# A change to a kernel

A Trainium2 kernel in Tile for eight cores. Each change is traced through the code before it is run; then its result is given, and at the end why.

## The inputs

From the reference program:

~~~python
D_MODEL = 1024
BATCH = 1
SEQ = 512
DEPTH = 2
N_MIXERS = 2
N_A_LAYERS = (DEPTH + 1) // 2
N_B_LAYERS = DEPTH // 2
RMS_EPS = 1e-6
NEG_INF = -1e30
A_GROUPS = ((128, 1), (512, 4), (2048, 16))
A_N_GROUPS = len(A_GROUPS)
A_HEADS = 16
A_HEAD_DIM = D_MODEL // A_HEADS
A_WIDTH = A_HEADS * A_HEAD_DIM
A_IN_WIDTH = A_N_GROUPS * 3 * A_WIDTH
ROPE_THETA = 10000.0
B_HEADS = 4
B_KEY_DIM = D_MODEL // 2 // B_HEADS
B_VAL_DIM = D_MODEL // B_HEADS
B_QK_WIDTH = B_HEADS * B_KEY_DIM
B_V_WIDTH = B_HEADS * B_VAL_DIM
B_GATE_RANK = 16
B_GATE_TAU = 16.0
B_CHUNK = 64
B_IN_WIDTH = 2 * B_QK_WIDTH + 2 * B_V_WIDTH + 2 * B_GATE_RANK
FFN_HIDDEN = -(-8 * D_MODEL // (3 * 256)) * 256
kernel_name = "hybrid_dilated_attn_gla_encoder"
_drawn_inputs = setup_float32
def setup_float32(seed: int = 0) -> dict:
    key = jax.random.key(0)
    ks = jax.random.split(key, 16)
    def nrm(k, shape, scale):
        return jax.random.normal(k, shape, jnp.float32) * scale
    return {
        "x": nrm(ks[0], (BATCH, SEQ, D_MODEL), 1.0),
        "attn_norm": 1.0 + nrm(ks[1], (DEPTH, D_MODEL), 0.02),
        "ffn_norm": 1.0 + nrm(ks[2], (DEPTH, D_MODEL), 0.02),
        "a_w_in": nrm(ks[3], (N_A_LAYERS, D_MODEL, A_IN_WIDTH), D_MODEL ** -0.5),
        "a_q_norm": 1.0 + nrm(ks[4], (N_A_LAYERS, A_N_GROUPS, A_HEAD_DIM), 0.02),
        "a_k_norm": 1.0 + nrm(ks[5], (N_A_LAYERS, A_N_GROUPS, A_HEAD_DIM), 0.02),
        "a_w_out": nrm(ks[6], (N_A_LAYERS, A_WIDTH, D_MODEL), A_WIDTH ** -0.5),
        "b_w_in": nrm(ks[7], (N_B_LAYERS, D_MODEL, B_IN_WIDTH), D_MODEL ** -0.5),
        "b_w_gate_f": nrm(ks[8], (N_B_LAYERS, B_GATE_RANK, B_QK_WIDTH), B_GATE_RANK ** -0.5),
        "b_gate_bias_f": nrm(ks[9], (N_B_LAYERS, B_QK_WIDTH), 0.1),
        "b_w_gate_b": nrm(ks[10], (N_B_LAYERS, B_GATE_RANK, B_QK_WIDTH), B_GATE_RANK ** -0.5),
        "b_gate_bias_b": nrm(ks[11], (N_B_LAYERS, B_QK_WIDTH), 0.1),
        "b_out_norm": 1.0 + nrm(ks[12], (N_B_LAYERS, B_HEADS, B_VAL_DIM), 0.02),
        "b_w_out": nrm(ks[13], (N_B_LAYERS, B_V_WIDTH, D_MODEL), B_V_WIDTH ** -0.5),
        "ffn_w_gate_up": nrm(ks[14], (DEPTH, D_MODEL, 2 * FFN_HIDDEN), D_MODEL ** -0.5),
        "ffn_w_down": nrm(ks[15], (DEPTH, FFN_HIDDEN, D_MODEL), FFN_HIDDEN ** -0.5),
    }
def setup_float32(seed=0):
    import zlib
    import numpy as np
    out = dict(_drawn_inputs(seed))
    spreads = {}
    factors = {'a_q_norm': 8.0,
     'a_k_norm': 8.0,
     'b_gate_bias_f': 3.728,
     'b_gate_bias_b': 3.617,
     'b_out_norm': 5.823}
    for name, (base, spread) in spreads.items():
        noise = np.random.default_rng([zlib.crc32(name.encode()), seed]).standard_normal(out[name].shape)
        drawn = base * np.exp(spread * noise) if base else spread * noise
        out[name] = __import__('jax').numpy.asarray(drawn.astype(out[name].dtype))
    for name, factor in factors.items():
        out[name] = (out[name] * factor).astype(out[name].dtype)
    return out
def setup_inputs():
    return {k: jnp.asarray(v).astype(jnp.bfloat16) for k, v in setup_float32(0).items()}
~~~

## The kernel

This version passes the check below. Parts that the changes do not touch are left out, as marked.

~~~python
import math
from contextlib import ExitStack
import ml_dtypes
import numpy as np
from concourse import bass, mybir
BF = mybir.dt.bfloat16
F16 = mybir.dt.float16
F32 = mybir.dt.float32
I32 = mybir.dt.int32
U16 = mybir.dt.uint16
AF = mybir.ActivationFunctionType
OP = mybir.AluOpType
AX = mybir.AxisListType
GROUPS = [list(range(8))]
ALL = ("core_a", "core_b", "hbm")
EPS = 1e-6
H = 352
def input_shard_spec():
    return {
        "ffn_norm": (None, ALL),
        "a_w_out": (None, None, ALL),
        "b_w_gate_f": (None, None, ("core_a", "core_b")),
        "b_gate_bias_f": (None, ("core_a", "core_b")),
        "b_w_gate_b": (None, None, ("core_a", "core_b")),
# ... lines 25 to 31 stand in the diff
    c["ident"] = np.eye(128)
    half = 32
    inv = (np.float32(10000.0) ** (-np.arange(half, dtype=np.float32) / np.float32(half))).astype(np.float32)
    ang = np.arange(512, dtype=np.float32)[None, :] * inv[:, None]
    c["cos"] = np.tile(np.cos(ang), (4, 1))
    c["sin"] = np.tile(np.sin(ang), (4, 1))
    rot = np.zeros((128, 128))
    for h in (0, 64):
        for m in range(32):
            rot[h + m + 32, h + m] = -1.0
            rot[h + m, h + m + 32] = 1.0
    c["rot"] = rot
# ... lines 44 to 50 left out
    tok = 4 * (q % 32) + q // 32
    s, t = tok[:, None], tok[None, :]
# ... lines 53 to 56 left out
    c["mt"] = np.stack([np.ones(128), tok <= 63, np.ones(128), tok >= 64], 1) / 16.0
# ... lines 58 to 62 left out
    for c_ in range(2):
        for pp in range(2):
            p = 2 * pp + row // 64
# ... lines 66 to 70 left out
            masks.append(np.concatenate([g0, g1, g2], 1))
# ... lines 72 to 75 left out
CONST1 = ("ident", "bd", "o256", "ones", "m1", "m2", "m3", "m4", "mt")
CONST5 = ("ident", "rot", "cos", "sin")
WIDTH5 = dict(ident=128, rot=128, cos=512, sin=512)
WIDTH1 = dict(ident=128, bd=128, o256=128, ones=2, m1=128, m2=128, m3=128, m4=128, mt=4)
def kernel(tc, ins, outs):
    nc = tc.nc
    out = outs[0]
    V, A, PE, SP = nc.vector, nc.scalar, nc.tensor, nc.sync
    mm = PE.matmul
# ... lines 85 to 90 left out
    with tc.sbuf_pool(name="w", bufs=1) as W, tc.sbuf_pool(name="tmp", bufs=3) as T, tc.psum_pool(name="ps", bufs=8) as P:
        pool_a = ExitStack()
        WA = pool_a.enter_context(tc.sbuf_pool(name="wa", bufs=1))
        def wt(shape, dt, name, tag=None):
            return W.tile(shape, dt, name=name, **({} if tag is None else {"tag": tag}))
        def ps(name, dt=F32):
            return P.tile([128, 512 if dt == F32 else 1024], dt, name=name, tag="ps")
        def tmp(shape, dt, name, bufs=None):
            if bufs is None:
                size = shape[1] * (4 if dt == F32 else 2)
                tag, bufs = {2048: ("t2048", 5), 1024: ("t1024", 14), 512: ("t512", 6)}.get(size, (name, 3))
                return T.tile(shape, dt, name=name, tag=tag, bufs=bufs)
            return T.tile(shape, dt, name=name, bufs=bufs)
        x = ins["x"][0]
        xt = [WA.tile([128, 1024], BF, name=f"xt{a}") for a in range(4)]
        grow = wt([14, 128], BF, "grow")
        grow2 = wt([4, 128], BF, "grow2")
        k1 = wt([128, c1.shape[1]], BF, "k1")
        k5 = WA.tile([128, 1280], F16, name="k5")
        for a in range(4):
            SP.dma_start(out=xt[a][:], in_=x[128 * a:128 * a + 128, :])
        attn_norm = ins["attn_norm"]
        A.dma_start(out=grow[0:8, :], in_=attn_norm[0].rearrange("(k p) -> k p", p=128))
        A.dma_start(out=k5[:, 0:128], in_=d5[:, 0:128])
        for i, n in enumerate(("a_q_norm", "a_k_norm")):
            for h in range(2):
                nc.gpsimd.dma_start(out=grow[8 + 3 * i:11 + 3 * i, 64 * h:64 * h + 64], in_=ins[n][0])
        SP.dma_start(out=k1[:], in_=d1[:, :])
# ... lines 119 to 121 left out
        K = {}
# ... lines 123 to 131 left out
        aw = ins["a_w_in"][0].rearrange("(k p) c -> p k c", p=128)
        order = [3 * g + i for g in range(3) for i in range(2)] + [5, 8, 2]
        wA = {}
        for n_, i in enumerate(order):
            wA[i] = WA.tile([128, 8, 128], BF, name=f"wA{i}")
            SP.dma_start(out=wA[i][:], in_=aw[:, :, bass.ds(pid * 128 + i * 1024, 128)])
            if n_ == 0:
                SP.dma_start(out=k5[:, 128:1280], in_=d5[:, 128:1280])
        k2 = WA.tile([128, 4, 512], BF, name="k2")
        SP.dma_start(out=k2[:], in_=d2[:, :].rearrange("p (a b) -> p a b", a=4))
        xo = WA.tile([128, 4, 128], BF, name="xo")
        SP.dma_start(out=xo[:], in_=x.rearrange("(j p) c -> j p c", p=4)[:, :, col])
        SP.dma_start(out=grow2[0:1, :], in_=attn_norm[1:2, col])
        SP.dma_start(out=grow2[1:3, :], in_=ins["ffn_norm"][:, :])
        SP.dma_start(out=grow2[3:4, :], in_=ins["b_out_norm"][0])
        k4 = wt([128, 256], F32, "k4")
        SP.dma_start(out=k4[:], in_=d4[:, :])
# ... lines 149 to 163 stand in the diff
        wkv = wt([128, 8, 3, 128], BF, "wkv")
        wr = wt([128, 8, 128], BF, "wr")
        wz = wt([128, 8, 32], BF, "wz")
        other = pid + 1 - 2 * (pid % 2)
        SP.dma_start(out=wz[:], in_=bw[:, :, 3072:3104])
        SP.dma_start(out=wr[:], in_=bw[:, :, bass.ds(pid * 128 + 2048, 128)])
        SP.dma_start(out=wq[:], in_=bw[:, :, bass.ds(head * 128, 128)])
        SP.dma_start(out=wkv[:, :, 0, :], in_=bw[:, :, bass.ds(head * 128 + 512, 128)])
        SP.dma_start(out=wkv[:, :, 1, :], in_=bw[:, :, bass.ds(pid * 128 + 1024, 128)])
        SP.dma_start(out=wkv[:, :, 2, :], in_=bw[:, :, bass.ds(other * 128 + 1024, 128)])
        wgb = wt([33, 256], BF, "wgb")
        nc.gpsimd.memset(wgb[:], 0.0)
        SP.dma_start(out=wgb[0:16, 0:128], in_=ins["b_w_gate_f"][0])
        SP.dma_start(out=wgb[16:32, 128:256], in_=ins["b_w_gate_b"][0])
        SP.dma_start(out=wgb[32:33, 0:128], in_=ins["b_gate_bias_f"][:, :])
        SP.dma_start(out=wgb[32:33, 128:256], in_=ins["b_gate_bias_b"][:, :])
        k3 = wt([128, 256], U16, "k3")
        SP.dma_start(out=k3[:], in_=d3[:, :])
        epst = wt([128, 2], F32, "epst")
        nc.gpsimd.memset(epst[:, 0:1], EPS)
# ... lines 184 to 187 left out
        ident, ident16 = K["ident"], K5["ident"]
        ev_i = [0]
        def evac(o_, i_):
            ev_i[0] += 1
            if ev_i[0] % 2:
                A.activation(o_, i_, AF.Copy)
            else:
                V.tensor_copy(o_, i_)
        cur = {}
        def open_collective(dsts):
            cur["stack"] = ExitStack()
            cur["cc"] = cur["stack"].enter_context(tc.collective(replica_groups=GROUPS, shared_outs=dsts, sems=len(dsts)))
            cur["n"] = 0
        def gather(dst, src, pat):
            cc = cur["cc"]
            sem = cc.sems[cur["n"]]
# ... lines 204 to 212 stand in the diff
        stack = ExitStack()
        stack.enter_context(ORDERED)
        A.preload_act_table_set("natural_log_exp_and_others")
        wu = tmp([128, 512], BF, "wu")
        V.memset(wu[:], 0.0)
        wup = ps("wup")
        for i in range(13):
            mm(wup[:], wu[:, 0:128], wu[:], start=True, stop=True)
        gcol = wt([128, 14], F32, "gcol")
        gcol2 = wt([128, 4], F32, "gcol2")
        hn = WA.tile([128, 8, 512], F16, name="hn")
        st = tmp([128, 12], F32, "st")
        junk = [tmp([128, 1024], BF, "junk") for _ in range(2)]
        xn = [tmp([128, 1024], F16, "xn") for _ in range(4)]
        def rstd(a):
            A.activation(st[:, 4 + a:6 + a], st[:, a:a + 2], AF.Ln, scale=1.0 / 1024, bias=epst[:, 0:1])
            A.activation(st[:, 8 + a:10 + a], st[:, 4 + a:6 + a], AF.Exp, scale=-0.5)
        V.tensor_tensor_reduce(junk[0][:], xt[0][:], xt[0][:], 1.0, 0.0, OP.mult, OP.add, st[:, 0:1])
        A.activation(junk[1][:], xt[1][:], AF.Square, accum_out=st[:, 1:2])
        rstd(0)
        A.activation(junk[1][:], xt[3][:], AF.Square, accum_out=st[:, 3:4])
        V.tensor_tensor_reduce(junk[0][:], xt[2][:], xt[2][:], 1.0, 0.0, OP.mult, OP.add, st[:, 2:3])
        rstd(2)
        gps = ps("gps", BF)
        PE.transpose(gps[:, 0:14], grow[0:14, :], ident[0:14, 0:14])
        tps = [ps("tp", F16) for _ in range(4)]
        def x_tr(a):
            V.tensor_scalar(xn[a][:], xt[a][:], st[:, 8 + a:9 + a], None, op0=OP.mult)
# ... lines 241 to 243 left out
        V.tensor_scalar(gcol[:, 8:11], gcol[:, 8:11], 0.125, None, op0=OP.mult)
        x_tr(2)
        x_tr(3)
        for half in ((0, 1), (2, 3)):
            for k in range(8):
                for a in half:
                    o = 512 * (k % 2) + 128 * a
                    PE.transpose(tps[k // 2][:, o:o + 128], xn[a][:, 128 * k:128 * k + 128], ident16)
        for k in range(8):
            src = tps[k // 2][:, 512 * (k % 2):512 * (k % 2) + 512]
            if k % 2 == 0:
                A.activation(hn[:, k, :], src, AF.Copy, scale=gcol[:, k:k + 1])
            else:
                V.tensor_scalar(hn[:, k, :], src, gcol[:, k:k + 1], None, op0=OP.mult)
# ... lines 258 to 262 left out
        def qk_mm(i):
            qps[i] = qp = ps("qp")
            for k in range(8):
                mm(qp[:], wA[i][:, k, :], hn[:, k, :], start=(k == 0), stop=(k == 7))
        def qk_tab(i):
            g, w = divmod(i, 3)
            gi = 8 + 3 * w + g
            cg = tmp([128, 512], F16, "cg")
# ... lines 271 to 274 left out
        def qk_a(i):
            sq = tmp([128, 512], BF, "sq")
# ... lines 277 to 283 left out
        def qk_b(i):
            sq, u1, u2 = u12[i]
            msp = ps("msp")
            mm(msp[:], K["bd"], sq[:], start=True, stop=True)
            rp = ps("rp")
# ... lines 289 to 291 left out
        def qk_c(i):
            g, w = divmod(i, 3)
            msp, rp = u12[i]
# ... lines 295 to 323 left out
        def v0_tile(u):
            lo, hi = max(0, 128 * u - 64), min(512, 128 * u + 64)
            po = 64 if u == 0 else 0
            vp = ps("vp")
            n = hi - lo
            for k in range(8):
                mm(vp[po:po + n, 0:128], hn[:, k, lo:hi], wA[2][:, k, :], start=(k == 0), stop=(k == 7))
            return lambda: evac(v0[po:po + n, u, :], vp[po:po + n, 0:128])
        ev = v12_tile(0)
        qk_b(qkt[5])
        qk_c(qkt[5])
        ev()
        for u in range(5):
            v0_tile(u)()
        xres = wt([128, 512], F32, "xres")
        qs = {kk: t[:].rearrange("q (j p) -> q p j", p=4) for kk, t in qk.items()}
        U = [dict(c=u // 4, pp=u // 2 % 2, h=u % 2) for u in range(8)]
        def at_score(u):
            c, pp, h = u["c"], u["pp"], u["h"]
            hs = slice(64 * h, 64 * h + 64)
            u["sc"] = sc = ps("sc")
            for i in range(4):
                p, b = 2 * pp + i // 2, 2 * c + i % 2
                mm(sc[32 * i:32 * i + 32, 0:256], qs[0, 0][hs, p, 32 * b:32 * b + 32], kpad[hs, 128 * b:128 * b + 256],
                   start=True, stop=True, skip_group_check=True)
            for g in (1, 2):
                for i in range(2):
                    mm(sc[64 * i:64 * i + 64, 128 + 128 * g:256 + 128 * g], qs[g, 0][hs, 2 * pp + i, 64 * c:64 * c + 64],
                       qs[g, 1][hs, 2 * pp + i, :], start=True, stop=True, skip_group_check=True)
        def at_max(u):
            u["nm"] = nm = tmp([128, 4], F32, "nm")
            u["ng"] = ng = tmp([128, 512], F32, "ng")
            V.tensor_tensor_reduce(ng[:], u["sc"][:], k2[:, 2 * u["c"] + u["pp"], :], -1.0, 3e38, OP.add, OP.min, nm[:, 0:1])
        def at_exp(u):
            nm = u["nm"]
            u["pe"] = pe = tmp([128, 512], F16, "pe")
            A.activation(pe[:], u["ng"][:], AF.Exp, scale=-1.0, bias=nm[:, 0:1], accum_out=nm[:, 1:2])
        def at_diag(u):
            nm = u["nm"]
            V.reciprocal(nm[:, 2:3], nm[:, 1:2])
            u["dg"] = dg = tmp([128, 128], F16, "dg")
            V.tensor_scalar(dg[:], ident16, nm[:, 2:3], None, op0=OP.mult)
        def at_pt(u):
            u["pt"] = pt = ps("pt")
            for i in range(4):
                mm(pt[:, 128 * i:128 * i + 128], u["pe"][:, 128 * i:128 * i + 128], u["dg"][:], start=True, stop=True)
            u["pts"] = pts = tmp([128, 512], F16, "pts")
            A.activation(pts[:], pt[:], AF.Copy)
        pos = {}
        def at_pv(u):
            c, pp, h = u["c"], u["pp"], u["h"]
            hs = slice(64 * h, 64 * h + 64)
            if h == 0:
                pos[c, pp] = ps("po")
            po, pts = pos[c, pp], u["pts"]
            for i in range(2):
                for g in (1, 2):
                    mm(po[hs, 64 * i:64 * i + 64], v12[:, 2 * pp + i, 128 * (g - 1) + 64 * h:128 * (g - 1) + 64 * h + 64],
                       pts[:, 128 + 128 * g + 64 * i:192 + 128 * g + 64 * i], start=(g == 1), stop=False, skip_group_check=True)
                for b in range(2):
                    o = 64 * i + 32 * b
                    for w in range(2):
# ... lines 386 to 491 stand in the diff
                at_score(U[s_])
                at_max(U[s_])
            if s_ in extra:
                vev = v12_tile(extra[s_])
            if 1 <= s_ < 9:
                at_diag(U[s_ - 1])
            if 2 <= s_ < 10:
                at_pt(U[s_ - 2])
            if s_ < 8:
                at_exp(U[s_])
            if 3 <= s_:
                at_pv(U[s_ - 3])
            if s_ in extra:
                vev()
            if s_ == 5:
                xps = ps("xps", BF)
                for p in range(4):
                    PE.transpose(xps[:, 128 * p:128 * p + 128], xo[:, p, :], ident)
                A.activation(xres[:].rearrange("q (c p j) -> q p c j", c=2, p=4), xps[:, 0:512].rearrange("q (p c j) -> q p c j", p=4, c=2), AF.Copy)
# ... lines 511 to 547 stand in the diff
        pool_a.close()
        WB = pools.enter_context(tc.sbuf_pool(name="wb", bufs=1, reuse_waits="tile"))
        class Half:
            def __init__(self, c):
                self.c = c
                self.t = {n_: WB.tile([128, 256], BF, name=f"{n_}T{c}") for n_ in "qkvx"}
                self.t["z"] = WB.tile([33, 256], BF, name=f"zT{c}")
                self.t["r"] = WB.tile([128, 256], F32, name=f"rT{c}")
                nc.gpsimd.memset(self.t["z"][32:33, :], 1.0)
                self.la = WB.tile([128, 2, 256], BF, name=f"la{c}")
                self.qt = WB.tile([128, 2, 256], BF, name=f"qt{c}")
                self.kt = WB.tile([128, 2, 256], BF, name=f"kt{c}")
                self.kv = WB.tile([128, 2, 3, 128], BF, name=f"kv{c}")
                self.ke = WB.tile([128, 2, 2, 128], BF, name=f"ke{c}")
                self.dec = WB.tile([128, 2, 2, 2], F32, name=f"dec{c}")
                self.am = WB.tile([128, 256], BF, name=f"am{c}")
# ... lines 564 to 570 stand in the diff
                    lhs, n = BW[n_]
                    for r in range(8):
                        mm(t[0:n, 256 * i:256 * i + 256], lhs(r), evb[:, self.c, r, 0:256], start=(r == 0), stop=(r == 7))
                    self.ps[n_] = t[0:n, 256 * i:256 * i + 256]
            def scale(self):
                rp = scale_b(self.dgs)
                self.rb = tmp([128, 256], F32, "rbB")
                A.activation(self.rb[:], rp[:, 0:256], AF.Copy)
            def ev(self, names):
                for n_ in names:
                    n = 32 if n_ == "z" else 128
                    V.tensor_tensor(self.t[n_][0:n, :].rearrange("q (w p j) -> q p w j", w=2, p=4),
                                    self.ps[n_].rearrange("q (p w j) -> q p w j", p=4, w=2),
                                    self.rb[0:n, :].rearrange("q (p w j) -> q p w j", p=4, w=2), op=OP.mult)
            def gates(self):
                gp = ps("gatep")
                for w in range(2):
                    mm(gp[:, 256 * w:256 * w + 256], self.t["z"][0:33, 128 * w:128 * w + 128], wgb[:], start=True, stop=True)
                ab = tmp([128, 512], F32, "ab")
                A.activation(ab[:], gp[:], AF.Abs)
                mn = tmp([128, 512], F32, "mn")
                V.tensor_scalar(mn[:], gp[:], 0.0, None, op0=OP.min)
                ex = tmp([128, 512], F32, "ex")
                A.activation(ex[:], ab[:], AF.Exp, scale=-1.0)
                l1 = tmp([128, 512], F32, "l1")
                A.activation(l1[:], ex[:], AF.Ln, bias=1.0)
                self.mn, self.l1 = mn, l1
            def gates2(self):
                V.tensor_tensor(self.la[:], self.mn[:].rearrange("q (a b) -> q a b", a=2),
                                self.l1[:].rearrange("q (a b) -> q a b", a=2), op=OP.subtract)
            def tokens(self):
                for w in range(2):
                    t = ps("kvp", BF)
                    for i, n_ in enumerate("kvx"):
                        PE.transpose(t[:, 128 * i:128 * i + 128], self.t[n_][:, 128 * w:128 * w + 128], ident)
                    V.tensor_copy(self.kv[:, w], t[:, 0:384].rearrange("q (a b) -> q a b", a=3))
            def decay(self):
                la = self.la
                bp = ps("bcum")
                for d in range(2):
                    for w in range(2):
                        o = 256 * d + 128 * w
                        mm(bp[:, o:o + 128], la[:, w, 128 * d:128 * d + 128], K["m1" if d == 0 else "m2"], start=True, stop=True)
                sp = ps("suf")
                for d in range(2):
                    for w in range(2):
                        o = 256 * d + 128 * w
                        mm(sp[:, o:o + 128], K["m3" if d == 0 else "m4"], la[:, w, 128 * d:128 * d + 128], start=True, stop=True)
                tot = ps("tot")
                for w in range(2):
                    for d in range(2):
                        o = 4 * w + 2 * d
                        mm(tot[:, o:o + 2], la[:, w, 128 * d:128 * d + 128], K["mt"][:, 2 * d:2 * d + 2], start=True, stop=True)
                self.en = en = tmp([128, 512], BF, "en")
                self.ep = ep = tmp([128, 512], BF, "ep")
                self.es = es = tmp([128, 512], BF, "es")
                A.activation(en[:], bp[:], AF.Exp, scale=-1.0)
                A.activation(ep[:], bp[:], AF.Exp, bias=epst[:, 1:2])
# ... lines 629 to 657 left out
            def out_mm(self):
                self.op = op = ps("opp")
                for e in range(2):
                    for w in range(2):
                        ws = slice(128 * w, 128 * w + 128)
                        jobs = [(self.kv[:, w, 1 + e, :], self.am[:, ws])]
                        for d in range(2):
                            if (d, 2 * self.c + w) in sx:
                                jobs.append((sx[d, 2 * self.c + w][:, 128 * e:128 * e + 128], self.qt[:, d, ws]))
                        o = 256 * e + 128 * w
                        for i, (l_, r_) in enumerate(jobs):
                            mm(op[:, o:o + 128], l_, r_, start=(i == 0), stop=(i == len(jobs) - 1))
                sq = tmp([128, 512], BF, "sq")
                A.activation(sq[:], op[:], AF.Square)
                msp = ps("omsp")
                for e in range(2):
                    mm(msp[:, 0:256], K["o256"], sq[:, 256 * e:256 * e + 256], start=(e == 0), stop=(e == 1))
                ln = tmp([128, 256], F32, "lnB")
                A.activation(ln[:], msp[:, 0:256], AF.Ln, bias=epst[:, 0:1])
                self.rq = tmp([128, 256], BF, "rqB")
                A.activation(self.rq[:], ln[:], AF.Exp, scale=-0.5)
            def out_ev(self, dst):
                V.tensor_tensor(self.sr[:], self.sr[:], self.rq[:], op=OP.mult)
                V.tensor_tensor(dst.rearrange("q (w j p) -> q w p j", w=2, p=4),
                                self.op[:, 0:256].rearrange("q (w p j) -> q w p j", w=2, p=4),
                                self.sr[:].rearrange("q (w p j) -> q w p j", w=2, p=4), op=OP.mult)
        sx = {}
        def state(name, prev, dec, kp):
            t = WB.tile([128, 256], F32, name=name)
            if prev is None:
                V.tensor_copy(t[:], kp)
            else:
                V.scalar_tensor_tensor(t[:], prev[:], dec, kp, op0=OP.mult, op1=OP.add)
            return t
        def enter(d, w, st):
            sx[d, w] = WB.tile([128, 256], BF, name=f"sx{d}{w}")
            A.activation(sx[d, w][:], st[:], AF.Copy, scale=G[w // 2].dec[:, w % 2, d, 1:2])
        G = [Half(c) for c in range(2)]
        def f1():
            A.preload_act_table_set("natural_log_exp_and_others")
            g = G[0]
            g.start()
            g.mm("zr")
            g.scale()
            g.mm("q")
            g.ev("zr")
        def f2():
            g = G[0]
            g.gates()
            g.mm("k")
        def f3():
            g, n = G
            g.ev("qk")
            g.silu_r()
            g.gates2()
            g.mm("vx")
            g.decay()
            g.ev("vx")
            g.tokens()
            g.mults()
            n.start()
# ... lines 719 to 728 stand in the diff
        n.mm("q")
        n.gates()
        n.ev("r")
        g.ends()
        n.mm("k")
        n.ev("qk")
        s1 = state("sf1", None, None, g.kvs(0, 0))
        n.silu_r()
        n.gates2()
        n.mm("vx")
        s2 = state("sf2", s1, g.dec[:, 1, 0, 0:1], g.kvs(0, 1))
        kb1 = state("kb1", None, None, g.kvs(1, 1))
        enter(0, 1, s1)
        n.decay()
        n.ev("vx")
        n.tokens()
        n.mults()
        n.ends()
        enter(0, 2, s2)
        n.intra()
        t2 = state("sb2", None, None, n.kvs(1, 1))
        enter(1, 2, t2)
        s3 = state("sf3", s2, n.dec[:, 0, 0, 0:1], n.kvs(0, 0))
# ... lines 752 to 793 stand in the diff
~~~

## The check

Each version is built for the chip and then run in the instruction-level simulator with its race detector on. The run must end, and the outputs must be finite and agree with the reference within bounds. A version can fail by a data race, a semaphore race, a deadlock, NaN or inf, wrong values, a read of memory that it has not written, or a refusal by the build. The simulator fills memory that was never written with NaN and refuses most reads of bytes that still belong to an earlier tile. Tile gives a tile its slot at its first write; tiles of one tag take their slots in the order in which the code first writes them, while other ready work may be reordered; a deadlock over slots is found when the kernel is built.

## Change 1, to the kernel above

~~~diff
--- before.py
+++ after.py
@@ -25,7 +25,7 @@
         "b_gate_bias_b": (None, ("core_a", "core_b")),
         "b_out_norm": (None, ("core_a", "core_b"), "hbm"),
         "b_w_out": (None, None, ALL),
-        "ffn_w_down": (None, ALL, None),
+        "ffn_w_down": (None, None, ALL),
     }
 def _constants():
     c = {}
@@ -149,15 +149,16 @@
         identf, onesf = k4[:, 0:128], k4[:, 128:256]
         wo = [wt([128, 8, 128], BF, f"wo{l}") for l in range(2)]
         wgu = [wt([128, 8, 2, H], BF, f"wgu{l}") for l in range(2)]
-        wd = [wt([128, 3, 1024], BF, f"wd{l}") for l in range(2)]
+        wd = [wt([128, 3, 8, 128], BF, f"wd{l}") for l in range(2)]
         def load_ffn(l):
             SP.dma_start(out=wo[l][:], in_=ins["a_w_out" if l == 0 else "b_w_out"][0].rearrange("(k p) c -> p k c", p=128))
             gu = ins["ffn_w_gate_up"][l].rearrange("(k p) c -> p k c", p=128)
             for i in range(2):
                 SP.dma_start(out=wgu[l][:, :, i, :], in_=gu[:, :, bass.ds(pid * H + i * 2816, H)])
-            dn = ins["ffn_w_down"][l]
-            SP.dma_start(out=wd[l][:, 0:2, :], in_=dn[0:256, :].rearrange("(k p) c -> p k c", p=128))
-            SP.dma_start(out=wd[l][0:96, 2, :], in_=dn[256:352, :])
+            dn = ins["ffn_w_down"][l].rearrange("(r h) c -> h r c", r=8)
+            for m in range(3):
+                n = 128 if m < 2 else 96
+                SP.dma_start(out=wd[l][0:n, m], in_=dn[128 * m:128 * m + n])
         load_ffn(0)
         bw = ins["b_w_in"][0].rearrange("(k p) c -> p k c", p=128)
         wq = wt([128, 8, 128], BF, "wq")
@@ -204,9 +205,6 @@
             cur["n"] += 1
             inc = cc.remote_dma_broadcast_einops(dst, src, remote_sem=sem, **pat)
             cc.wait_inc(sem, inc, acquire=[dst])
-        def receive_tiles(l):
-            return [(wt([128, 8, 256], BF, f"eo{l}{c}", f"eo{c}"), wt([128, 8, 260], BF, f"ev{l}{c}", f"ev{c}"),
-                     wt([128, 8, 256], BF, f"rcv{l}{c}", f"rcv{c}")) for c in range(2)]
         AG = dict(repeat="R p f -> S p R f")
         A2A = dict(rearrange="R p S f -> S p R f")
         ORDERED = tc.manual_schedule(engines={mybir.EngineType.PE, mybir.EngineType.DVE, mybir.EngineType.Activation})
@@ -386,106 +384,138 @@
                         mm(po[hs, o:o + 32], v0[:, 2 * c + b + w, 64 * h:64 * h + 64], pts[:, 128 * w + o:128 * w + o + 32],
                            start=False, stop=(b == 1 and w == 1), skip_group_check=True)
             if h == 1:
-                V.tensor_copy(oca[c][:, 128 * pp:128 * pp + 128], po[:, 0:128])
-        def stat_a(pay, hf, gain):
-            sq = tmp([128, 256], BF, "hsq")
+                o = oca[2 * c + pp]
+                V.tensor_copy(o[:], po[:, 0:128])
+                gather(CA[c].eo[pp], o[:], AG)
+        def stat_a(pay, hf, gain, n=256):
+            sq = tmp([128, n], BF, "hsq")
             V.tensor_tensor(sq[:], hf, hf, op=OP.mult)
-            A.activation(pay[:, 0:256], hf, AF.Copy, scale=gain)
+            A.activation(pay[:, 0:n], hf, AF.Copy, scale=gain)
             return sq
-        def stat_b(pay, sq):
+        def stat_b(pay, sq, n=256):
+            b = n // 128
             sp = ps("sp")
-            for s_ in range(2):
+            for s_ in range(b):
                 mm(sp[:, s_:s_ + 1], sq[:, 128 * s_:128 * s_ + 128], K["ones"][:, 0:1], start=True, stop=True)
-            V.tensor_scalar(pay[:, 256:258], sp[:, 0:2], EPS / 8, None, op0=OP.add)
-            V.scalar_tensor_tensor(pay[:, 258:260], sp[:, 0:2], EPS / 8, pay[:, 256:258], op0=OP.add, op1=OP.subtract)
-        def scale_a(ev):
-            ms = tmp([128, 2], F32, "ms")
-            V.tensor_reduce(ms[:], ev[:, :, 256:260].rearrange("p r (h s) -> p s r h", h=2), axis=AX.XY, op=OP.add)
-            y = tmp([128, 2], F32, "ny0")
+            V.tensor_scalar(pay[:, n:n + b], sp[:, 0:b], EPS / 8, None, op0=OP.add)
+            V.scalar_tensor_tensor(pay[:, n + b:n + 2 * b], sp[:, 0:b], EPS / 8, pay[:, n:n + b], op0=OP.add, op1=OP.subtract)
+        def scale_a(ev, n=256):
+            b = n // 128
+            ms = tmp([128, b], F32, "ms")
+            V.tensor_reduce(ms[:], ev[:, :, n:n + 2 * b].rearrange("p r (h s) -> p s r h", h=2), axis=AX.XY, op=OP.add)
+            y = tmp([128, b], F32, "ny0")
             V.tensor_scalar(y[:].bitcast(I32), ms[:].bitcast(I32), -0.5, 1597463007.0, op0=OP.mult, op1=OP.add)
             for c_ in (-3.0, -12.0):
-                t, z = tmp([128, 2], F32, "nt"), tmp([128, 2], F32, "ny")
-                for s_ in range(2):
+                t, z = tmp([128, b], F32, "nt"), tmp([128, b], F32, "ny")
+                for s_ in range(b):
                     V.scalar_tensor_tensor(t[:, s_:s_ + 1], y[:, s_:s_ + 1], ms[:, s_:s_ + 1], y[:, s_:s_ + 1], op0=OP.mult, op1=OP.mult)
-                for s_ in range(2):
+                for s_ in range(b):
                     V.scalar_tensor_tensor(z[:, s_:s_ + 1], t[:, s_:s_ + 1], c_, y[:, s_:s_ + 1], op0=OP.add, op1=OP.mult)
                 y = z
             dgs = []
-            for s_ in range(2):
+            for s_ in range(b):
                 dg = tmp([128, 128], F32, "dgf")
                 V.tensor_scalar(dg[:], identf, y[:, s_:s_ + 1], 1.0 / 16, op0=OP.mult, op1=OP.mult)
                 dgs.append(dg)
-            return dgs
+            return dgs, y
         def scale_b(dgs):
             rp = ps("rbp")
-            for s_ in range(2):
-                mm(rp[:, 128 * s_:128 * s_ + 128], onesf, dgs[s_][:], start=True, stop=True)
+            for s_, dg in enumerate(dgs):
+                mm(rp[:, 128 * s_:128 * s_ + 128], onesf, dg[:], start=True, stop=True)
             return rp
+        def hidden(m):
+            return 128 if m < 2 else 96
         class Chunk:
-            pass
-        def out_proj_send(C):
-            gather(C.eo[:], C.oc[:], AG)
-        def out_proj_a(C):
-            l, c = C.l, C.c
-            op = ps("op")
-            for r in range(8):
-                mm(op[:, 0:256], wo[l][:, r, :], C.eo[:, r, :], start=(r == 0), stop=(r == 7))
-            C.hf = wt([128, 256], F32, f"hf{l}{c}", f"hf{c}")
-            V.tensor_tensor(C.hf[:], op[:, 0:256], C.res, op=OP.add)
-            C.pay = wt([128, 260], BF, f"pay{l}{c}", f"pay{c}")
-            C.sq = stat_a(C.pay, C.hf[:], gcol2[:, 1 + l:2 + l])
-        def out_proj_b(C):
-            stat_b(C.pay, C.sq)
-            gather(C.ev[:], C.pay[:], AG)
-        def gate_up(C, m):
-            l, c = C.l, C.c
-            n = 128 if m < 2 else 96
-            if m == 0:
-                C.hid = wt([128, 3, 256], BF, f"hid{l}{c}", f"hid{c}")
-                C.rb = wt([128, 256], F32, f"rb{l}{c}", f"rb{c}")
-                dgs = scale_a(C.ev)
-            gp, up = ps("gp"), ps("up")
-            for i, t in enumerate((gp, up)):
+            def __init__(self, l, n, slot, res, tiles):
+                self.l, self.n, self.slot, self.res = l, n, slot, res
+                self.eo, self.ev, self.ha = tiles
+            def tile(self, shape, dt, name):
+                return wt(shape, dt, f"{name}_{self.l}{self.slot}", f"{name}_{self.slot}")
+            def out_proj_a(self):
+                l, n = self.l, self.n
+                op = ps("op")
+                w = n // len(self.eo)
                 for r in range(8):
-                    mm(t[0:n, 0:256], wgu[l][:, r, i, 128 * m:128 * m + n], C.ev[:, r, 0:256], start=(r == 0), stop=(r == 7))
-            if m == 0:
-                rp = scale_b(dgs)
-                A.activation(C.rb[:], rp[:, 0:256], AF.Copy)
-            gs = tmp([128, 256], BF, "gs")
-            V.tensor_tensor(gs[0:n, :], gp[0:n, 0:256], C.rb[0:n, :], op=OP.mult)
-            sl = tmp([128, 256], BF, "sl")
-            A.activation(sl[0:n, :], gs[0:n, :], AF.Silu)
-            V.tensor_tensor(C.hid[0:n, m, :], up[0:n, 0:256], sl[0:n, :], op=OP.mult)
-        def down(C):
-            l, c = C.l, C.c
-            C.snd = wt([128, 8, 256], BF, f"snd{l}{c}", f"snd{c}")
-            for r2 in range(4):
-                dp = ps("dp")
-                for i in range(2):
-                    r = 2 * r2 + i
-                    for m in range(3):
-                        n = 128 if m < 2 else 96
-                        mm(dp[:, 256 * i:256 * i + 256], wd[l][0:n, m, 128 * r:128 * r + 128], C.hid[0:n, m, :], start=(m == 0), stop=(m == 2))
-                evac(C.snd[:, 2 * r2:2 * r2 + 2, :], dp[:].rearrange("p (a b) -> p a b", a=2))
-            gather(C.rcv[:], C.snd[:], A2A)
-        def reduce_a(C, out_):
-            ap = ps("ap")
-            for r in range(8):
-                mm(ap[:, 0:256], ident, C.rcv[:, r, :], start=(r == 0), stop=(r == 7))
-            yt = tmp([128, 256], F32, "yt")
-            V.tensor_tensor(yt[:], ap[:, 0:256], C.rb[:], op=OP.mult)
-            V.tensor_tensor(out_, yt[:], C.hf[:], op=OP.add)
+                    for i, e in enumerate(self.eo):
+                        mm(op[:, w * i:w * i + w], wo[l][:, r, :], e[:, r, :], start=(r == 0 and i == 0), stop=(r == 7), skip_group_check=True)
+                self.hf = self.tile([128, n], F32, "hf")
+                V.tensor_tensor(self.hf[:], op[:, 0:n], self.res, op=OP.add)
+                self.pay = self.tile([128, n + n // 32 // 2], BF, "pay")
+                self.sq = stat_a(self.pay, self.hf[:], gcol2[:, 1 + l:2 + l], n)
+            def out_proj_b(self):
+                stat_b(self.pay, self.sq, self.n)
+                gather(self.ev, self.pay[:, 0:self.n + self.n // 64], AG)
+            def gate_up(self, m):
+                l, n, h = self.l, self.n, hidden(m)
+                if m == 0:
+                    self.hid = self.tile([128, 3, n], BF, "hid")
+                    self.rb = self.tile([128, n], F32, "rb")
+                    dgs, self.y = scale_a(self.ev, n)
+                gp = ps("gp")
+                up = gp if n == 128 else ps("up")
+                o = 128 if n == 128 else 0
+                for i, t in enumerate((gp[0:h, 0:n], up[0:h, o:o + n])):
+                    for r in range(8):
+                        mm(t, wgu[l][:, r, i, 128 * m:128 * m + h], self.ev[:, r, 0:n], start=(r == 0), stop=(r == 7))
+                if m == 0:
+                    rp = scale_b(dgs)
+                    A.activation(self.rb[:], rp[:, 0:n], AF.Copy)
+                gs = tmp([128, n], BF, "gs")
+                V.tensor_tensor(gs[0:h, :], gp[0:h, 0:n], self.rb[0:h, :], op=OP.mult)
+                sl = tmp([128, n], BF, "sl")
+                A.activation(sl[0:h, :], gs[0:h, :], AF.Silu)
+                V.tensor_tensor(self.hid[0:h, m, :], up[0:h, o:o + n], sl[0:h, :], op=OP.mult)
+                gather(self.ha[0:h, m], self.hid[0:h, m, :], AG)
+            def down(self, ms=(0, 1, 2)):
+                if ms[0] == 0:
+                    self.dp = ps("dp")
+                for m in ms:
+                    h = hidden(m)
+                    for r in range(8):
+                        mm(self.dp[:, 0:self.n], wd[self.l][0:h, m, r, :], self.ha[0:h, m, r, :], start=(m == 0 and r == 0),
+                           stop=(m == 2 and r == 7), skip_group_check=True)
+            def add(self, out_):
+                yt = tmp([128, self.n], F32, "yt")
+                V.tensor_tensor(yt[:], self.dp[:, 0:self.n], self.rb[:], op=OP.mult)
+                V.tensor_tensor(out_, yt[:], self.hf[:], op=OP.add)
+            def down_t(self, ms=(0, 1, 2)):
+                b = self.n // 128
+                if ms[0] == 0:
+                    self.dt = [ps("dt") for _ in range(b)]
+                for m in ms:
+                    h = hidden(m)
+                    for s_ in range(b):
+                        for r in range(8):
+                            mm(self.dt[s_][:, 0:128], self.ha[0:h, m, r, 128 * s_:128 * s_ + 128], wd[self.l][0:h, m, r, :],
+                               start=(m == 0 and r == 0), stop=(m == 2 and r == 7), skip_group_check=True)
+            def residual_t(self):
+                b = self.n // 128
+                t = ps("hft")
+                for s_ in range(b):
+                    PE.transpose(t[:, 128 * s_:128 * s_ + 128], self.hf[:, 128 * s_:128 * s_ + 128], identf)
+                self.hft = self.tile([128, self.n], F32, "hft")
+                A.activation(self.hft[:], t[:, 0:self.n], AF.Copy)
+                self.yr = self.tile([128, b], F32, "yr")
+                V.tensor_scalar(self.yr[:], self.y[:], 1.0 / 16, None, op0=OP.mult)
+            def finish(self, ef, tok):
+                b = self.n // 128
+                pf = self.tile([128, b, 128], BF, "pf")
+                for s_ in range(b):
+                    V.scalar_tensor_tensor(pf[:, s_, :], self.dt[s_][:, 0:128], self.yr[:, s_:s_ + 1], self.hft[:, 128 * s_:128 * s_ + 128],
+                                           op0=OP.mult, op1=OP.add)
+                gather(ef, pf[:], dict(repeat="R p t f -> S p t R f"))
+                SP.dma_start(out=out[0, tok:tok + self.n, :].rearrange("(t p) (r f) -> p t r f", p=128, r=8), in_=ef)
         h2 = wt([128, 512], F32, "h2")
         evb = wt([128, 2, 8, 260], BF, "evb")
-        rt = receive_tiles(0)
-        open_collective([t[:] for ts in rt for t in ts] + [evb[:, c] for c in range(2)])
-        oca = [wt([128, 256], BF, f"oca{c}") for c in range(2)]
-        CA = []
+        oca = [wt([128, 128], BF, f"oca{i}") for i in range(4)]
+        dsts, CA = [], []
         for c in range(2):
-            C = Chunk()
-            C.l, C.c, C.oc, C.res = 0, c, oca[c], xres[:, 256 * c:256 * c + 256]
-            C.eo, C.ev, C.rcv = rt[c]
-            CA.append(C)
+            eo = wt([128, 2, 8, 128], BF, f"eo0{c}", f"eo{c}")
+            ev = wt([128, 8, 260], BF, f"ev0{c}", f"ev{c}")
+            ha = wt([128, 3, 8, 256], BF, f"ha0{c}", f"ha{c}")
+            CA.append(Chunk(0, 256, c, xres[:, 256 * c:256 * c + 256], ([eo[:, 0], eo[:, 1]], ev[:], ha)))
+            dsts += [eo[:, 0], eo[:, 1], ev[:], ha[:, 0], ha[:, 1], ha[0:96, 2], evb[:, c]]
+        open_collective(dsts)
         extra = {0: 1, 1: 2, 2: 3}
         for s_ in range(11):
             if s_ < 8:
@@ -511,37 +541,17 @@
                 gps2 = ps("gps2", BF)
                 PE.transpose(gps2[:, 0:4], grow2[0:4, :], ident[0:4, 0:4])
                 V.tensor_copy(gcol2[:], gps2[:, 0:4])
-            if s_ == 6:
-                out_proj_send(CA[0])
-        out_proj_send(CA[1])
-        out_proj_a(CA[0])
-        out_proj_b(CA[0])
-        def reduce_b(C):
-            c = C.c
-            reduce_a(C, h2[:, 256 * c:256 * c + 256])
+        A.preload_act_table(AF.Silu)
+        CA[0].out_proj_a()
+        CA[0].out_proj_b()
+        def next_a(C):
+            c = C.slot
+            C.add(h2[:, 256 * c:256 * c + 256])
             C.payb = wt([128, 260], BF, f"payb{c}")
             C.sq = stat_a(C.payb, h2[:, 256 * c:256 * c + 256], gcol2[:, 0:1])
-        def reduce_c(C):
+        def next_b(C):
             stat_b(C.payb, C.sq)
-            gather(evb[:, C.c], C.payb[:], AG)
-        def ffn_order(CC, red_a, red_b, f1, f2, f3):
-            out_proj_a(CC[1])
-            gate_up(CC[0], 0)
-            out_proj_b(CC[1])
-            gate_up(CC[0], 1)
-            gate_up(CC[0], 2)
-            down(CC[0])
-            gate_up(CC[1], 0)
-            gate_up(CC[1], 1)
-            red_a(CC[0])
-            gate_up(CC[1], 2)
-            red_b(CC[0])
-            down(CC[1])
-            f1()
-            red_a(CC[1])
-            f2()
-            red_b(CC[1])
-            f3()
+            gather(evb[:, C.slot], C.payb[:], AG)
         pools = ExitStack()
         BW = dict(z=(lambda r: wz[:, r, :], 32), r=(lambda r: wr[:, r, :], 128), q=(lambda r: wq[:, r, :], 128),
                   k=(lambda r: wkv[:, r, 0, :], 128), v=(lambda r: wkv[:, r, 1, :], 128), x=(lambda r: wkv[:, r, 2, :], 128))
@@ -564,7 +574,7 @@
                 self.sr = WB.tile([128, 256], BF, name=f"sr{c}")
                 self.ps = {}
             def start(self):
-                self.dgs = scale_a(evb[:, self.c])
+                self.dgs, _ = scale_a(evb[:, self.c])
             def mm(self, names):
                 t = ps("bp")
                 for i, n_ in enumerate(names):
@@ -719,10 +729,28 @@
             n.mm("zr")
             g.intra()
             n.scale()
-        ffn_order(CA, reduce_b, reduce_c, f1, f2, f3)
+        C0, C1 = CA
+        C1.out_proj_a()
+        C0.gate_up(0)
+        C1.out_proj_b()
+        C0.gate_up(1)
+        C0.gate_up(2)
+        C1.gate_up(0)
+        C1.gate_up(1)
+        C0.down()
+        next_a(C0)
+        C1.gate_up(2)
+        next_b(C0)
+        C1.down((0, 1))
+        f1()
+        C1.down((2,))
+        next_a(C1)
+        f2()
+        next_b(C1)
+        f3()
         cur["stack"].close()
         for t in (wo[1], wgu[1], wd[1]):
-            nc.gpsimd.memset(t[0:1, 0, 0:1] if len(t.shape) == 3 else t[0:1, 0, 0, 0:1], 0.0)
+            V.memset(t[0:1, 0, 0:1] if len(t.shape) == 3 else t[0:1, 0, 0, 0:1], 0.0)
         load_ffn(1)
         g, n = G
         n.ev("z")
@@ -752,42 +780,58 @@
         enter(0, 3, s3)
         t1 = state("sb1", t2, n.dec[:, 0, 1, 0:1], n.kvs(1, 0))
         t0 = state("sb0", t1, g.dec[:, 1, 1, 0:1], kb1[:])
-        rt = receive_tiles(1)
-        ef = [wt([128, 2, 8, 128], BF, f"ef{c}") for c in range(2)]
-        open_collective([t[:] for ts in rt for t in ts] + [t[:] for t in ef])
         ob = [wt([128, 256], BF, f"ob{c}") for c in range(2)]
-        CB = [None, None]
-        for c in (1, 0):
-            C = CB[c] = Chunk()
-            C.l, C.c, C.oc = 1, c, ob[c]
-            C.eo, C.ev, C.rcv = rt[c]
-            resn = wt([128, 256], F32, f"resn{c}")
-            nc.gpsimd.tensor_copy(resn[:].rearrange("q (j p) -> q j p", p=4), h2[:, 256 * c:256 * c + 256].rearrange("q (p j) -> q j p", p=4))
-            C.res = resn[:]
-        CB = CB[::-1]
+        dsts, CB = [], []
+        eo0, eo1 = wt([128, 2, 8, 128], BF, "eo10", "eo0"), wt([128, 8, 256], BF, "eo11", "eo1")
+        ev0, ev1 = wt([128, 2, 8, 130], BF, "ev10", "ev0"), wt([128, 8, 260], BF, "ev11", "ev1")
+        ha0, ha1 = wt([128, 2, 3, 8, 128], BF, "ha10", "ha0"), wt([128, 3, 8, 256], BF, "ha11", "ha1")
+        ef0, ef1 = [wt([128, 2, 8, 128], BF, f"ef{c}") for c in range(2)]
+        resn = []
+        for c in range(2):
+            r_ = wt([128, 256], F32, f"resn{c}")
+            nc.gpsimd.tensor_copy(r_[:].rearrange("q (j p) -> q j p", p=4), h2[:, 256 * c:256 * c + 256].rearrange("q (p j) -> q j p", p=4))
+            resn.append(r_)
+        CX = Chunk(1, 256, 1, resn[1][:], ([eo1[:]], ev1[:], ha1))
+        CY = [Chunk(1, 128, f"y{i}", resn[0][:, 128 * i:128 * i + 128], ([eo0[:, i]], ev0[:, i], ha0[:, i])) for i in range(2)]
+        for C in (CX, *CY):
+            dsts += [C.eo[0], C.ev] + [C.ha[0:hidden(m), m] for m in range(3)]
+        open_collective(dsts + [ef1[:], ef0[:, 0:1], ef0[:, 1:2]])
         n.out_mm()
         enter(1, 1, t1)
         enter(1, 0, t0)
         g.out_mm()
-        for C in CB:
-            G[C.c].out_ev(C.oc[:])
-            out_proj_send(C)
+        n.out_ev(ob[1][:])
+        gather(CX.eo[0], ob[1][:], AG)
+        g.out_ev(ob[0][:])
+        for i in range(2):
+            gather(CY[i].eo[0], ob[0][:, 128 * i:128 * i + 128], AG)
         A.preload_act_table(AF.Silu)
-        out_proj_a(CB[0])
-        out_proj_b(CB[0])
-        def fin_a(C):
-            C.fin = tmp([128, 256], BF, "fin")
-            reduce_a(C, C.fin[:])
-        def fin_b(C):
-            c = C.c
-            fp = ps("fp", BF)
-            for s_ in range(2):
-                PE.transpose(fp[:, 128 * s_:128 * s_ + 128], C.fin[:, 128 * s_:128 * s_ + 128], ident)
-            pf = wt([128, 2, 128], BF, f"pf{c}")
-            V.tensor_copy(pf[:], fp[:, 0:256].rearrange("q (a b) -> q a b", a=2))
-            gather(ef[c][:], pf[:], dict(repeat="R p t f -> S p t R f"))
-            SP.dma_start(out=out[0, 256 * c:256 * c + 256, :].rearrange("(t p) (r f) -> p t r f", p=128, r=8), in_=ef[c][:])
-        ffn_order(CB, fin_a, fin_b, *[lambda: None] * 3)
+        Y0, Y1 = CY
+        CX.out_proj_a()
+        CX.out_proj_b()
+        Y0.out_proj_a()
+        Y1.out_proj_a()
+        Y0.out_proj_b()
+        Y1.out_proj_b()
+        CX.gate_up(0)
+        CX.gate_up(1)
+        CX.gate_up(2)
+        CX.residual_t()
+        Y0.gate_up(0)
+        Y0.gate_up(1)
+        Y0.gate_up(2)
+        CX.down_t()
+        CX.finish(ef1[:], 256)
+        Y0.residual_t()
+        Y1.gate_up(0)
+        Y1.gate_up(1)
+        Y1.gate_up(2)
+        Y1.residual_t()
+        Y0.down_t()
+        Y0.finish(ef0[:, 0:1], 0)
+        Y1.down_t((0, 1))
+        Y1.down_t((2,))
+        Y1.finish(ef0[:, 1:2], 128)
         cur["stack"].close()
         stack.close()
         pools.close()
~~~

### Trace

1. Hunks in order.
 - `ffn_w_down` becomes column-sharded.
 - `wd` becomes `[128, 3, 8, 128]`, loaded by three DMAs.
 - `receive_tiles` goes.
 - `at_pv` evacuates into four `oca` tiles and gathers each.
 - `stat_a`, `stat_b` and `scale_a` take `n`, and `scale_a` also returns `y`.
 - `Chunk` gains methods. The hidden activations are gathered into `ha`, which replaces `snd`, `rcv` and the reduce.
 - Layer 1 splits its first half into two 128-token chunks, with tags `_y0` and `_y1`.
 - The end uses `down_t`, `residual_t` and `finish`.
 - The three memsets move to the Vector engine.

2. Weights. FFN_HIDDEN is 11·256 = 2816 and 2816/8 = 352 = H. `dn` is `[352, 8, 128]`. For m = 0, 1 and 2 the rows are 0:128, 128:256 and 256:352, so `wd[p, m, r, :]` is hidden row 352r + 128m + p. Gate/up on core r loads columns `pid * H`, so the R axis of the gathered `ha` agrees with the r axis of `wd`. Rows 96 to 127 of m = 2 are never loaded. Every read uses `0:h` with h = 96, so they are not touched.

3. Are there as many semaphores as gathers? In layer 0 each c lists two eo, ev, three ha and evb, so 14. The calls are 4 + 2 + 6 + 2 = 14. In layer 1 three chunks list five each, plus three ef, so 18. The calls are 3 eo, 3 ev, 9 ha and 3 ef, also 18. `sem = cc.sems[cur["n"]]` with `cur["n"] += 1` gives each gather its own semaphore, whatever the order of `dsts`. The 96-partition gather names `ha[0:96, 2]` in the list and `self.ha[0:h, m]` in the call, the same region.

4. Does `out_proj_a` lose a sum by two column groups in one bank? For r = 0, i = 0 the start clears the bank's bits and writes columns 0:128. For r = 0, i = 1 `start=(r == 0 and i == 0)` is false, so clear bits make it overwrite columns 128:256. Trips r = 1 to 7 add to both. The Trainium skill's PSUM page allows exactly this: `first_mm` only on the first matmul in the bank, with disjoint columns.

5. `gate_up` with n = 128 puts `up` in gp's bank at column 128. The gp group runs r = 0 to 7 before the up group's start. That start clears bits, not data, and gp is not accumulated again. Both readers are Vector instructions with one PSUM input each. `down` has one start, at m = 0, r = 0. Splitting it as `(0, 1)` and `(2,)` keeps the same `self.dp`, and f1 takes other `ps` tiles. `down_t` uses a separate tile per s_.

6. Widths. For n = 256, `n + n // 32 // 2` = 260 and the gather slice is 256 + 4. For n = 128 the values are 128 + 2 and 128 + 2. `ev0[:, i]` is `[128, 8, 130]`. In `scale_a` the statistic columns are 128:130, viewed with h = 2 and s = 1: the high and low parts `stat_b` wrote. No unwritten column is read.

7. Does `y` survive until `residual_t`? It lives in tag `ny` with three slots, and each `scale_a` writes two. `CX.residual_t()` precedes `Y0.gate_up(0)`, and `Y0.residual_t()` precedes `Y1.gate_up(0)`. So the last reader always comes before the tile that would need its slot. `yr` keeps the value for `finish`.

8. Slot cycles. Tag t512 has six slots. Across `C1.out_proj_a`, `C0.gate_up(0)` and `C1.out_proj_b`, one sq waits behind two dgf, gs and sl: five. For Y, hsq has two live of three. PSUM in f1 holds dp, the zr tile, rbp and the q tile. dp is freed at `next_a(C1)` before f2 adds gatep and k. That is under eight, so no cycle shows.

9. Mathematics of the end. `down_t` has `ha` tokens as the stationary operand and `wd` as the moving one, so partitions are tokens. `stat_b` also left token sums on partitions, so `yr[:, s_]` scales the right token. `hf` is transposed in F32 against `identf`. `finish` adds dt·yr + hft, with one PSUM input. `hid` already carries the gate's scale inside Silu, and the remaining factor is the up scale, `rb` = y/16. Layer 0 multiplies dp by `rb` in `add`. The store maps t, p to row tok + 128t + p.

10. Activation tables: Silu is preloaded before `CA[0].out_proj_a()`. The last layer-0 Silu is in `C1.gate_up(2)`, before f1's preload. Layer 1 preloads Silu after both `out_ev`.

11. Space. W grows by ha 24,576 less rcv and snd 16,384, then hid 1,536, hf 1,024, pay 576, rb 1,024, hft 2,048 and yr 96. T gains hsq, gs and sl, 2,304. Growth is 16,800 bytes. Printed W is about 136,640, T 31,392 and WA 42,496: 210,528 against roughly 212,992. The tiles qk, kpad, v0 and v12 are in left-out lines and need more. If every W tag is reserved while WA is open, this overruns; if late tags take space only at first write, ef, ob, resn, hft and the y tiles come after `pool_a.close()` and it fits. The printed lines do not decide it, so this stays an open risk.

12. Does the memset change matter? `V.memset` writes `wo[1]`, `wgu[1]` and `wd[1]` before `load_ffn(1)`. The four-dimensional index covers the new `wd`. The later DMA overwrites the byte and Tile orders the two.

13. Weighing. No race, miscount or wrong index was found. The riskiest new access is the partial `ha` gather, closed by `0:h` on writer, list and reader alike. The remaining doubt is SBUF space, which would be a build refusal. The forecast is a pass, with modest confidence.

Verdict before the run: it passes the check (chance of passing: 60 in 100).

### Result

The version was refused by the build.

~~~text
ValueError: Not enough space for pool "wa" with 51 kb per partition, max_allocated=0 in MemoryType.SB. There was 43.75 kb per partition left
Pool allocated at kernel.py:107
~~~

## Trying a fix

Step 11 found this fault: W reserves its late tags while WA is open. The message gives pool "wa" 51 kb against 43.75 kb left, so 7,424 bytes are missing. The repair moves tiles first written after `pool_a.close()` into WB, which takes WA's place.

~~~diff
--- before.py
+++ after.py
@@ -431,4 +431,6 @@
                 self.eo, self.ev, self.ha = tiles
             def tile(self, shape, dt, name):
+                if self.l == 1:
+                    return WB.tile(shape, dt, name=f"{name}_{self.l}{self.slot}")
                 return wt(shape, dt, f"{name}_{self.l}{self.slot}", f"{name}_{self.slot}")
             def out_proj_a(self):
@@ -781,5 +783,5 @@
         t1 = state("sb1", t2, n.dec[:, 0, 1, 0:1], n.kvs(1, 0))
         t0 = state("sb0", t1, g.dec[:, 1, 1, 0:1], kb1[:])
-        ob = [wt([128, 256], BF, f"ob{c}") for c in range(2)]
+        ob = [WB.tile([128, 256], BF, name=f"ob{c}") for c in range(2)]
         dsts, CB = [], []
         eo0, eo1 = wt([128, 2, 8, 128], BF, "eo10", "eo0"), wt([128, 8, 256], BF, "eo11", "eo1")
@@ -789,5 +791,5 @@
         resn = []
         for c in range(2):
-            r_ = wt([128, 256], F32, f"resn{c}")
+            r_ = WB.tile([128, 256], F32, name=f"resn{c}")
             nc.gpsimd.tensor_copy(r_[:].rearrange("q (j p) -> q j p", p=4), h2[:, 256 * c:256 * c + 256].rearrange("q (p j) -> q j p", p=4))
             resn.append(r_)
~~~

W loses 3,072 bytes of ob and resn, 5,760 of the y tiles and 1,568 of hft, yr and pf: 10,400, above the 7,424 missing. WB grows to about 45,312 printed bytes against about 55,200, with left-out lines likely small. No collective destination moves, and WB stays open to the end. The new risk is a second fault that the refusal hid, such as the 96-partition gather or a slot cycle. A pass is more likely than not. Chance of passing: 66 in 100.

The patched version passed the check.

The patched version passes, so the space is enough and no slot cycle or fault in the partial `ha` gather shows in the check; it was not run on a chip. The patch cures the fault for the check and gives up nothing of the change. "Step 11 found this fault" overstates: the step left it "an open risk". "left-out lines likely small" was a guess. For `CX`, the tiles `hid`, `hf`, `pay` and `rb` leave the `W` tags that they shared with layer 0 and take space of their own in `WB`.

## Why change 1 failed

The open pools `w` and `tmp` are charged in full, late tags included, before `wa` gets its space. With `qk`, `kpad`, `v0` and `v12` inferred as two-byte tiles of 5 × 1,024, 1,280, 1,280 and 2,048 bytes, `wa` comes to 52,224 bytes. The change adds about 16,800 to `w` and `tmp`; without it about 61,600 would have been left, which protected the earlier kernel.

On a chip. The build refuses this version, so no program exists and nothing reaches a chip.

The trace in hindsight. Step 11 formed almost the right total: 212,992 less its 136,640 and 31,392 leaves 44,960, within 160 bytes of what the build reports. It then named but did not add the remaining `wa` tiles, `qk`, `kpad`, `v0` and `v12`, although their uses are printed: `v0_tile(u)` for five u, `v12[:, 2 * pp + i, ...]`, `kpad[hs, 128 * b:128 * b + 256]` and the `qk` entries of 512 tokens. Added at their likely sizes, the sum is about 220,256 and overruns.

The step also left open "if late tags take space only at first write". A slot is given at first write, but inside a pool whose space is already reserved. The code points to this: `WB` is opened after `pool_a.close()` so that later tiles share space with `wa`, which would be needless if late `W` tags cost nothing before their use. The patched version passes by moving such tiles there.

Step 13 set this aside as a "remaining doubt" although one of its two branches was a certain refusal. The growth in step 11, 16,800 bytes, recounts correctly.

To carry over. When a change enlarges or adds tags in a pool that stays open around another pool, add every tag of the outer pools, late ones included, to the inner pool's tiles, inferring left-out shapes from their uses. A tile first needed after the inner pool closes takes nothing from the inner pool's space if it comes from a pool opened after that close, or if it shares a tag already counted whose slots are large enough.
